# One transformer block with spatial gating, attention, memory attention and product-key experts

A Trainium2 kernel in Tile, and a series of changes to it. Each change is traced through the code, then its result is given.

Weights stream through `wtile`: a DMA fills `w`, ScalarE copies it to the float32r tile `wh`, and VectorE, with GpSimdE for some tiles, writes the remainder `wl`. The generators `dense`, `dense_t`, `u_steps` and `v_steps` accumulate wh and wl products in PSUM banks, while side generators with attention, norm and selection steps are advanced between their yields. The expert stage evaluates 224 tokens against all 16384 experts, with gates that pass through the DRAM tile `gd`, and serves the last 32 tokens by gathered rows. The list `tracks` fixes at which of the 256 main steps each of its side generators advances. Order comes from dependencies recorded on tile accesses, from slot releases in the pools `big` (7), `mid` (8), `stream`, `small` and the three PSUM pools, and from `issue_after` edges.

## The inputs

The reference program's inputs, by name, type and shape:

~~~text
x: float32 [1, 256, 2048]
mem: float32 [1, 256, 2048]
g_mix: float32 [1, 2048]
w_in: float32 [1, 2048, 9216]
sg_ln_g: float32 [1, 1024]
sg_ln_b: float32 [1, 1024]
sg_w_s: float32 [1, 4, 128, 128]
sg_b_s: float32 [1, 4, 128]
att_rel_bias: float32 [1, 8, 257]
w_up_a: float32 [1, 1024, 2048]
w_up_b: float32 [1, 1024, 2048]
w_out: float32 [1, 2048, 2048]
g_mem_q: float32 [1, 2048]
g_mem_kv: float32 [1, 2048]
mem_w_q: float32 [1, 2048, 2048]
mem_w_kv: float32 [1, 2048, 4096]
mem_w_o: float32 [1, 2048, 2048]
g_ffn: float32 [1, 2048]
peer_w_q: float32 [1, 2048, 2048]
peer_sub_keys: float32 [1, 2, 128, 128]
peer_u: float32 [1, 16384, 2048]
peer_v: float32 [1, 16384, 2048]
g_final: float32 [2048]
~~~

## The kernel

This version passes the check below.

~~~python
from contextlib import ExitStack, nullcontext
from itertools import chain
import concourse.bass as bass
import concourse.tile as tile
from concourse import mybir
from concourse._compat import with_exitstack
from concourse.masks import make_identity
F32 = mybir.dt.float32
F32R = mybir.dt.float32r
F16 = mybir.dt.float16
U32 = mybir.dt.uint32
AF = mybir.ActivationFunctionType
ALU = mybir.AluOpType
AX = mybir.AxisListType
P = 128
S = 256
D = 2048
NK = D // P
EPS = 1e-6
NEG = -1e30
LOW = -3.0e38
TOPK = 16
HEADS = 8
GSCALE = 32768.0
TB = 8
SP = 32
T = S - SP
NG = P // SP
@with_exitstack
def block_kernel(ctx: ExitStack, tc: tile.TileContext, a: dict, out: bass.AP):
    nc = tc.nc
    const = ctx.enter_context(tc.tile_pool(name="const", bufs=1))
    stream = ctx.enter_context(tc.tile_pool(name="stream", bufs=2))
    big = ctx.enter_context(tc.tile_pool(name="big", bufs=7))
    mid = ctx.enter_context(tc.tile_pool(name="mid", bufs=8))
    small = ctx.enter_context(tc.tile_pool(name="small", bufs=2))
    ps_acc = ctx.enter_context(tc.tile_pool(name="ps_acc", bufs=4, space=bass.MemoryType.PSUM))
    ps_t = ctx.enter_context(tc.tile_pool(name="ps_t", bufs=2, space=bass.MemoryType.PSUM))
    dram = ctx.enter_context(tc.tile_pool(name="dram", bufs=1, space=bass.MemoryType.DRAM))
    ps_m = ctx.enter_context(tc.tile_pool(name="ps_m", bufs=2, space=bass.MemoryType.PSUM))
    def X(shape, dtype, name):
        return big.tile(shape, dtype, tag="X", name=name)
    def M(shape, dtype, name):
        return mid.tile(shape, dtype, tag="M", name=name)
    def acc(name):
        return ps_acc.tile([P, 512], F32, tag="acc", name=name)
    def pst(name):
        return ps_t.tile([P, 512], F32, tag="pst", name=name)
    def psm(name):
        return ps_m.tile([P, 512], F32, tag="psm", name=name)
    h = X([P, 2, D], F32, "h")
    def load_x(f):
        fs = slice(f * 512, (f + 1) * 512)
        nc.sync.dma_start(h[:, :, fs], a["x"].rearrange("(b p) d -> p b d", b=2)[:, :, fs])
    load_x(0)
    ident = const.tile([P, P], F32, tag="ident", name="ident")
    make_identity(nc, ident)
    gcols = const.tile([P, 4, NK], F32, tag="gcols", name="gcols")
    nc.scalar.dma_start(gcols, a["g_cols"])
    iota = const.tile([P, P], F32, tag="iota", name="iota")
    nc.gpsimd.iota(iota, [[1, P]], base=0, channel_multiplier=0, allow_small_or_imprecise_dtypes=True)
    iotax = const.tile([P, P, 2], F16, tag="iotax", name="iotax")
    nc.gpsimd.iota(iotax, [[1, P], [0, 2]], base=0, channel_multiplier=0, allow_small_or_imprecise_dtypes=True)
    mhalf = const.tile([P, 2], F32, tag="mhalf", name="mhalf")
    nc.vector.memset(mhalf, -0.5)
    n_w = [0]
    last_split = [None]
    def wtile(src, pool=0, parts=1):
        n_w[0] += 1
        w = stream.tile([P, D], F32, tag="w", name=f"w{n_w[0]}", bufs=3)
        nc.sync.dma_start(w, src)
        wh = stream.tile([P, D], F32R, tag="wh", name=f"wh{n_w[0]}")
        wl = stream.tile([P, D], F32R, tag="wl", name=f"wl{n_w[0]}")
        n = D // parts
        for i in range(parts):
            c = slice(i * n, (i + 1) * n)
            with tc.issue_after(after[-1]) if parts == 4 else nullcontext():
                nc.scalar.copy(wh[:, c], w[:, c])
            if not pool:
                last_split[0] = nc.vector.tensor_tensor(wl[:, c], w[:, c], wh[:, c].bitcast(F32), op=ALU.subtract).ins
        if pool:
            for e, c in ((nc.vector, slice(0, D - pool)), (nc.gpsimd, slice(D - pool, D))):
                i = e.tensor_tensor(wl[:, c], w[:, c], wh[:, c].bitcast(F32), op=ALU.subtract).ins
                if e is nc.vector:
                    last_split[0] = i
        return wh, wl
    def split(dst_h, dst_l, src):
        nc.scalar.copy(dst_h, src)
        nc.vector.tensor_tensor(dst_l, src, dst_h.bitcast(F32), op=ALU.subtract)
    def dense(name, src, g, xT, nkc, done):
        po = [acc(f"{name}_{b}") for b in range(2)]
        for kc in range(nkc):
            wh, wl = wtile(src[g, kc])
            wh = wh.rearrange("p (k f) -> p k f", k=4)
            wl = wl.rearrange("p (k f) -> p k f", k=4)
            steps = [(kc * 4 + k, k, b, slice(b * P, (b + 1) * P)) for k in range(4) for b in range(2)]
            for kk, k, b, t in steps:
                for x in range(2):
                    nc.tensor.matmul(po[b], xT[x][:, kk, t], wh[:, k, :], start=(kk + x == 0), stop=False)
            for kk, k, b, t in steps:
                nc.tensor.matmul(po[b], xT[0][:, kk, t], wl[:, k, :], start=False, stop=(kk == nkc * 4 - 1))
            if kc == nkc - 1:
                for b in range(2):
                    done(b, po[b])
            yield
    def dense_t(name, src, g, xT, nkc, done, parts=1, ahead=None):
        po = [acc(f"{name}_{f}") for f in range(4)]
        last = nkc * 4 - 1
        for kc in range(nkc):
            wh, wl = wtile(src[g, kc], 0, parts)
            if ahead:
                next(ahead, None)
            wh = wh.rearrange("p (k f) -> p k f", k=4)
            wl = wl.rearrange("p (k f) -> p k f", k=4)
            ks = [(f, k) for k in range(4) for f in range(4)] if parts == 4 else [(f, k) for f in range(4) for k in range(4)]
            for f, k in ks:
                fs = slice(f * P, (f + 1) * P)
                kk = kc * 4 + k
                nc.tensor.matmul(po[f], wh[:, k, fs], xT.both(kk), start=(kk == 0), stop=False)
            for f, k in ks:
                fs = slice(f * P, (f + 1) * P)
                kk = kc * 4 + k
                nc.tensor.matmul(po[f][:, 0:S], wl[:, k, fs], xT[0][:, kk, :], start=False, stop=(kk == last))
                if kk == last:
                    def add(dst, ps=po[f]):
                        nc.scalar.copy(dst, ps[:, S : 2 * S])
                        nc.vector.tensor_tensor(dst, ps[:, 0:S], dst, op=ALU.add)
                    done(f, add)
            yield
    def run(main, side=(), every=1, after=0):
        side = iter(side)
        for i, _ in enumerate(main):
            if i >= after and (i - after) % every == every - 1:
                next(side, None)
    def new_ssq(name):
        return small.tile([P, 2, 4], F32, tag="ssq", name=f"ssq_{name}", bufs=2)
    def sumsq(src, b, f, ssq):
        junk = small.tile([P, 512], F32, tag="junk", name="junk", bufs=1)
        nc.scalar.activation(junk, src[:, b, f * 512 : (f + 1) * 512], AF.Square, accum_out=ssq[:, b, f : f + 1])
    def rstd_of(ssq, name, r=None):
        if r is None:
            r = small.tile([P, 2], F32, tag="rstd", name=f"rstd_{name}", bufs=4)
        nc.vector.tensor_reduce(r, ssq, axis=AX.X, op=ALU.add)
        nc.vector.tensor_scalar(r, r, 1.0 / D, EPS, op0=ALU.mult, op1=ALU.add)
        nc.gpsimd.tensor_tensor(r, r, mhalf, op=ALU.pow)
        return r
    def transpose_split(src, k0, nk, dst, name, gi=None, n=S):
        for kp in range(nk // 2):
            pt = pst(f"pt_{name}_{k0}_{kp}")
            for kk in range(2):
                k = kp * 2 + kk
                for b in range(2):
                    nc.tensor.transpose(
                        pt[:, kk * S + b * P : kk * S + (b + 1) * P], src[:, b, k * P : (k + 1) * P], ident
                    )
            k = k0 + 2 * kp
            if gi is None:
                split(dst[0][:, k : k + 2, :], dst[1][:, k : k + 2, :], pt.rearrange("p (k t) -> p k t", k=2))
                continue
            for kk in range(2):
                g = gcols[:, gi, k + kk : k + kk + 1]
                ps = pt[:, kk * S : kk * S + n]
                last = nc.scalar.activation(dst[0][:, k + kk, :], ps, AF.Copy, scale=g).ins
                nc.vector.scalar_tensor_tensor(
                    dst[1][:, k + kk, :], ps, g, dst[0][:, k + kk, :].bitcast(F32), op0=ALU.mult, op1=ALU.subtract
                )
        return last if gi is not None else None
    class Both:
        def __init__(self, name, n=S):
            self.tiles = [X([P, NK // 2, 2, n], F32R, f"{name}{i}") for i in range(2)]
        def both(self, k):
            return self.tiles[k // 8][:, k % 8].rearrange("p e t -> p (e t)")
        def __getitem__(self, i):
            return Part(self, i)
    class Part:
        def __init__(self, of, i):
            self.of, self.i = of, i
        def __getitem__(self, at):
            p, k, t = at
            if isinstance(k, slice):
                return self.of.tiles[k.start // 8][p, k.start % 8 : (k.stop - 1) % 8 + 1, self.i, t]
            return self.of.tiles[k // 8][p, k % 8, self.i, t]
    def norm_steps(name, src, r, gi, dst, n=S):
        xn = X([P, 2, D], F32, f"xn_{name}")
        for q in range(4):
            f = slice(q * 512, (q + 1) * 512)
            for b in range(2):
                nc.scalar.activation(xn[:, b, f], src[:, b, f], AF.Copy, scale=r[:, b : b + 1])
            transpose_split(xn[:, :, f], 4 * q, 4, dst, name, gi, n)
            yield
    def bcast_rows(dst, src_row):
        nc.gpsimd.dma_start(dst, src_row.partition_broadcast(P))
    ssq = new_ssq("x")
    xT = Both("x")
    after = []
    def x_steps():
        for q in range(4):
            if q:
                load_x(q)
            after.append(transpose_split(h[:, :, q * 512 : (q + 1) * 512], 4 * q, 4, xT, "x", 0))
            yield
    x_side = x_steps()
    next(x_side)
    def stat_steps():
        for f in range(4):
            with tc.issue_after(after[-1]):
                for b in range(2):
                    sumsq(h, b, f, ssq)
            yield
        rstd_of(ssq, "x", rx)
        nc.vector.tensor_scalar(rq, rx, float(P) ** -0.5, None, op0=ALU.mult)
        dg = M([P, 3, P], F32, "dg")
        nc.gpsimd.memset(dg[:, 2, :], 1.0)
        ps = psm("ps_rbc")
        for b in range(2):
            nc.vector.tensor_scalar(dg[:, b, :], ident, rx[:, b : b + 1], None, op0=ALU.mult)
            nc.tensor.matmul(ps[:, b * P : (b + 1) * P], dg[:, 2, :], dg[:, b, :], start=True, stop=True)
        nc.vector.tensor_copy(rbc, ps[:, 0:S])
        yield
    rx = small.tile([P, 2], F32, tag="rx", name="rx", bufs=1)
    rq = small.tile([P, 2], F32, tag="rq", name="rq", bufs=1)
    rbc = small.tile([P, S], F32, tag="rbc", name="rbc", bufs=1)
    qk = X([P, 2, HEADS, S], F32, "qk")
    vv = X([P, 2, 2, 1024], F32, "vv")
    def qk_done(i):
        def done(f, add):
            o = qk[:, i // 2, (i % 2) * 4 + f, :]
            add(o)
            if i >= 2:
                nc.vector.tensor_tensor(o, o, rbc, op=ALU.mult)
        return done
    def vv_done(s, i, func):
        def done(b, ps):
            nc.scalar.activation(vv[:, s, b, i * 512 : (i + 1) * 512], ps, func, scale=rx[:, b : b + 1])
        return done
    scs = []
    def score_steps():
        for hp in range(HEADS // 2):
            bias = M([P, 2, 384], F32, f"bias{hp}")
            nc.gpsimd.dma_start(bias, a["rel"][:, 2 * hp : 2 * hp + 2, :])
            sc = M([P, 2, 384], F32, f"sc{hp}")
            scs.append(sc)
            for e in range(2):
                hd = 2 * hp + e
                ps = psm(f"ps_sc{hd}")
                nc.tensor.matmul(ps[:, 0:P], qk[:, 0, hd, 0:P], qk[:, 1, hd, 0:P], start=True, stop=True)
                nc.tensor.matmul(ps[:, P : P + S], qk[:, 0, hd, P:S], qk[:, 1, hd, :], start=True, stop=True)
                for b, sl in ((0, slice(0, P)), (1, slice(P, 384))):
                    nc.vector.scalar_tensor_tensor(
                        sc[:, e, sl], ps[:, sl], rq[:, b : b + 1], bias[:, e, sl], op0=ALU.mult, op1=ALU.add
                    )
            nc.vector.memset(sc[0:64, :, 64:128], NEG)
            nc.vector.memset(sc[0:64, :, 320:384], NEG)
            st = small.tile([P, 3, 2, 2], F32, tag="ast", name=f"ast{hp}")
            nc.vector.tensor_reduce(st[:, 0, :, 0], sc[:, :, 0:P], axis=AX.X, op=ALU.max)
            nc.vector.tensor_reduce(st[:, 0, :, 1], sc[:, :, P:384], axis=AX.X, op=ALU.max)
            nc.vector.tensor_scalar(st[:, 0], st[:, 0], -1.0, None, op0=ALU.mult)
            for e in range(2):
                for b, sl in ((0, slice(0, P)), (1, slice(P, 384))):
                    nc.scalar.activation(
                        sc[:, e, sl], sc[:, e, sl], AF.Exp, bias=st[:, 0, e, b : b + 1],
                        accum_out=st[:, 1, e, b : b + 1],
                    )
            nc.vector.reciprocal(st[:, 2], st[:, 1])
            for b, sl, n in ((0, slice(0, P), P), (1, slice(P, 384), S)):
                nc.vector.tensor_tensor(
                    sc[:, :, sl], sc[:, :, sl], st[:, 2, :, b].unsqueeze(2).to_broadcast([P, 2, n]), op=ALU.mult
                )
            yield
    yB = X([P, 2, HEADS, S], F32R, "yB")
    def pv_steps():
        for hd in range(HEADS):
            sc = scs[hd // 2][:, hd % 2, :]
            pt = pst(f"pt_at{hd}")
            for c in range(3):
                nc.tensor.transpose(pt[:, c * P : (c + 1) * P], sc[:, c * P : (c + 1) * P], ident)
            pT = small.tile([P, 384], F32, tag="junk", name=f"pT{hd}", bufs=1)
            nc.scalar.copy(pT, pt[:, 0:384])
            yield
            ps = psm(f"ps_pv{hd}")
            hs = slice(hd * P, (hd + 1) * P)
            nc.tensor.matmul(ps[:, 0:S], vv[:, 0, 0, hs], pT[:, 0:S], start=True, stop=False)
            nc.tensor.matmul(ps[:, P:S], vv[:, 0, 1, hs], pT[:, S:384], start=False, stop=True)
            split(yB[:, 0, hd, :], yB[:, 1, hd, :], ps[:, 0:S])
            if hd % 2:
                yield
    w_in = a["w_in"]
    side = ()
    for i in range(4):
        run(dense_t(f"qk{i}", w_in, 4 + i, xT, 4, qk_done(i), 2 if i else 4, None if i else x_side), side)
        if i == 0:
            side = stat_steps()
    side = score_steps()
    for i in range(2):
        run(dense(f"va{i}", w_in, 8 + i, xT, 4, vv_done(0, i, AF.Copy)), side, 2)
    side = pv_steps()
    for i in range(2):
        run(dense(f"sv{i}", w_in, 2 + i, xT, 4, vv_done(1, i, AF.Gelu)), side, 1, 2 - 2 * i)
    lng = M([P, 1024], F32, "lng")
    bcast_rows(lng, a["sg_ln_g"])
    lnb = M([P, 1024], F32, "lnb")
    bcast_rows(lnb, a["sg_ln_b"])
    lst = small.tile([P, 2, 2, 6], F32, tag="lst", name="lst", bufs=1)
    lmv = small.tile([P, 2, 2], F32, tag="lmv", name="lmv", bufs=1)
    lrs = small.tile([P, 2], F32, tag="lrs", name="lrs", bufs=1)
    for b in range(2):
        for i in range(2):
            nc.vector.bn_stats(lst[:, b, i, :], vv[:, 1, b, i * 512 : (i + 1) * 512])
        nc.vector.bn_aggr(lmv[:, b, :], lst[:, b, :, :])
    nc.vector.tensor_scalar(lrs, lmv[:, :, 1], EPS, None, op0=ALU.add)
    nc.gpsimd.tensor_tensor(lrs, lrs, mhalf, op=ALU.pow)
    for b in range(2):
        v = vv[:, 1, b, :]
        nc.vector.tensor_scalar(v, v, lmv[:, b, 0:1], lrs[:, b : b + 1], op0=ALU.subtract, op1=ALU.mult)
        nc.vector.tensor_tensor(v, v, lng, op=ALU.mult)
        nc.vector.tensor_tensor(v, v, lnb, op=ALU.add)
    uT = X([P, 8, S], F32, "uT")
    def u_done(i):
        def done(f, add):
            u = uT[:, i * 4 + f, :]
            add(u)
            nc.vector.tensor_tensor(u, u, rbc, op=ALU.mult)
            nc.scalar.activation(u, u, AF.Gelu)
        return done
    for i in range(2):
        run(dense_t(f"su{i}", w_in, i, xT, 4, u_done(i)), side)
    run(side)
    wsT = M([P, 4, P], F32, "wsT")
    nc.gpsimd.dma_start(wsT, a["w_sT"])
    nc.gpsimd.memset(wsT[64:128, :, 0:64], 0.0)
    bs = M([P, 4, P], F32, "bs")
    bcast_rows(bs.rearrange("p g i -> p (g i)"), a["b_s"])
    yA = X([P, 2, 8, S], F32R, "yA")
    def spatial_steps():
        for g in range(4):
            ps = psm(f"ps_sg{g}")
            for e in range(2):
                c = slice((2 * g + e) * P, (2 * g + e + 1) * P)
                for b in range(2):
                    o = (e * 2 + b) * P
                    nc.tensor.matmul(ps[:, o : o + P], vv[:, 1, b, c], wsT[:, g, :], start=True, stop=True)
            y = small.tile([P, 4, P], F32, tag="junk", name=f"y{g}", bufs=1)
            nc.vector.tensor_tensor(
                y,
                ps.rearrange("p (n i) -> p n i", n=4),
                bs[:, g, :].unsqueeze(1).to_broadcast([P, 4, P]),
                op=ALU.add,
            )
            y2 = y.rearrange("p (e b) i -> p e (b i)", e=2)
            nc.vector.tensor_tensor(y2, y2, uT[:, 2 * g : 2 * g + 2, :], op=ALU.mult)
            split(yA[:, 0, 2 * g : 2 * g + 2, :], yA[:, 1, 2 * g : 2 * g + 2, :], y2)
            yield
    side = spatial_steps()
    mT = None
    for f in range(4):
        sg = [M([P, 2, 512], F32, f"sg{f}{i}") for i in range(2)]
        def gate_done(i):
            def done(b, ps):
                nc.scalar.activation(sg[i][:, b, :], ps, AF.Sigmoid, scale=rx[:, b : b + 1])
            return done
        def up_done(i):
            def done(b, ps):
                nc.vector.tensor_tensor(sg[i][:, b, :], ps, sg[i][:, b, :], op=ALU.mult)
                if i == 1:
                    nc.vector.tensor_tensor(sg[0][:, b, :], sg[0][:, b, :], sg[1][:, b, :], op=ALU.add)
            return done
        for i in range(2):
            run(dense(f"g{i}{f}", w_in, 10 + 4 * i + f, xT, 4, gate_done(i)), side)
        for i, (y, w) in enumerate(((yA, "w_up_a"), (yB, "w_up_b"))):
            run(dense(f"u{i}{f}", a[w], f, (y[:, 0], y[:, 1]), 2, up_done(i)), side)
        if mT is None:
            mT = Both("m")
        def merged_steps(f=f, src=sg[0]):
            transpose_split(src, 4 * f, 4, mT, "m")
            yield
        side = merged_steps()
    def residual(name, w, xT_, ssq_, sides, keep=None):
        for f in range(4):
            fs = slice(f * 512, (f + 1) * 512)
            def done(b, ps):
                nc.vector.tensor_tensor(h[:, b, fs], h[:, b, fs], ps, op=ALU.add)
                sumsq(h, b, f, ssq_)
                if keep is not None:
                    nc.gpsimd.dma_start(keep[b * P : (b + 1) * P, fs], h[:, b, fs])
            run(dense(f"{name}{f}", w, f, xT_, 4, done), sides(f))
    def raw_steps(name, f, dst, gi):
        transpose_split(h[:, :, f * 512 : (f + 1) * 512], 4 * f, 4, dst, name, gi)
        yield
    mem = X([P, 2, D], F32, "mem")
    for b in range(2):
        nc.gpsimd.dma_start(mem[:, b, :], a["mem"][b * P : (b + 1) * P, :])
    ssm = new_ssq("mem")
    for b in range(2):
        for f in range(4):
            sumsq(mem, b, f, ssm)
    rm = rstd_of(ssm, "mem")
    ssq = new_ssq("h1")
    memT, hT = None, None
    first = side
    def sides(f):
        nonlocal memT, hT
        if f == 0:
            return first
        if f == 1:
            return ()
        if f == 2:
            memT = Both("mem")
            return norm_steps("mem", mem, rm, 2, memT)
        return ()
    residual("wo", a["w_out"], mT, ssq, sides)
    hT = Both("hq")
    def hq_steps():
        for f in range(4):
            transpose_split(h[:, :, f * 512 : (f + 1) * 512], 4 * f, 4, hT, "hq", 1)
            yield
    rh = rstd_of(ssq, "hq")
    nrh = small.tile([P, 2, 2], F32, tag="nrh", name="nrh", bufs=1)
    for i in range(2):
        nc.vector.tensor_scalar(nrh[:, i, :], rh, (1.0 - 2.0 * i) * 512.0 ** -0.5, None, op0=ALU.mult)
    kT = (X([P, NK, S], F32R, "kTh"), X([P, NK, S], F32R, "kTl"))
    sums = {}
    def add_split(f, add, dst_h, dst_l):
        if f == 0:
            sums[0] = M([P, 4, S], F32, "sum")
        add(sums[0][:, f, :])
        split(dst_h, dst_l, sums[0][:, f, :])
    side = hq_steps()
    for i in range(4):
        def done(f, add, i=i):
            add_split(f, add, kT[0][:, i * 4 + f, :], kT[1][:, i * 4 + f, :])
        run(dense_t(f"mk{i}", a["mem_w_kv"], i, memT, 4, done), side)
    pTs = []
    def product(o, ah, al, bh, bl, start, stop):
        nc.tensor.matmul(o, ah, bh, start=start, stop=False)
        nc.tensor.matmul(o, ah, bl, start=False, stop=False)
        nc.tensor.matmul(o, al, bh, start=False, stop=stop)
    def mem_score(hd, qh):
        ps = psm(f"ps_ms{hd}")
        for b in range(2):
            for f in range(4):
                t, k = slice(b * P, (b + 1) * P), hd * 4 + f
                product(
                    ps[:, b * S : (b + 1) * S], qh[0][:, f, t], qh[1][:, f, t], kT[0][:, k, :], kT[1][:, k, :],
                    f == 0, f == 3,
                )
        st = small.tile([P, 3, 2], F32, tag="mst", name=f"mst{hd}")
        nc.vector.tensor_reduce(st[:, 0], ps.rearrange("p (b m) -> p b m", b=2), axis=AX.X, op=ALU.max)
        nc.vector.tensor_tensor(st[:, 0], st[:, 0], nrh[:, 1, :], op=ALU.mult)
        pr = M([P, 2, S], F32, f"pr{hd}")
        for b in range(2):
            nc.scalar.activation(
                pr[:, b, :], ps[:, b * S : (b + 1) * S], AF.Exp, bias=st[:, 0, b : b + 1],
                scale=nrh[:, 0, b : b + 1], accum_out=st[:, 1, b : b + 1],
            )
        nc.vector.reciprocal(st[:, 2], st[:, 1])
        for b in range(2):
            nc.vector.tensor_scalar(pr[:, b, :], pr[:, b, :], st[:, 2, b : b + 1], None, op0=ALU.mult)
        yield
        yield
        pt = pst(f"pt_m{hd}")
        for m in range(2):
            for b in range(2):
                nc.tensor.transpose(
                    pt[:, m * S + b * P : m * S + (b + 1) * P], pr[:, b, m * P : (m + 1) * P], ident
                )
        pT = M([P, 2, 2, S], F32R, f"pT{hd}")
        split(pT[:, 0], pT[:, 1], pt.rearrange("p (m t) -> p m t", m=2))
        pTs.append(pT)
        yield
    side = ()
    for hd in range(4):
        qh = [M([P, 4, S], F32R, f"mq{hd}{i}") for i in range(2)]
        def done(f, add, qh=qh):
            add_split(f, add, qh[0][:, f, :], qh[1][:, f, :])
        run(dense_t(f"mq{hd}", a["mem_w_q"], hd, hT, 4, done), side)
        side = mem_score(hd, qh)
    mV = (X([P, 2, D], F32R, "mVh"), X([P, 2, D], F32R, "mVl"))
    oT = None
    def mem_pv(hd):
        for j in range(2):
            ps = psm(f"ps_o{hd}_{j}")
            for e in range(2):
                f = hd * 4 + j * 2 + e
                for m in range(2):
                    v = slice(f * P, (f + 1) * P)
                    product(
                        ps[:, e * S : (e + 1) * S], mV[0][:, m, v], mV[1][:, m, v], pTs[hd][:, 0, m, :],
                        pTs[hd][:, 1, m, :], m == 0, m == 1,
                    )
            f = hd * 4 + j * 2
            split(oT[0][:, f : f + 2, :], oT[1][:, f : f + 2, :], ps.rearrange("p (e t) -> p e t", e=2))
            yield
    for i in range(4):
        def done(b, ps, i=i):
            fs = slice(i * 512, (i + 1) * 512)
            split(mV[0][:, b, fs], mV[1][:, b, fs], ps)
        run(dense(f"mv{i}", a["mem_w_kv"], 4 + i, memT, 4, done), side)
        if oT is None:
            oT = Both("o")
        side = mem_pv(i)
    ssq = new_ssq("h2")
    gT_ = None
    first = side
    def sides(f):
        nonlocal gT_
        if f == 0:
            return first
        if gT_ is None:
            gT_ = Both("hf")
        return raw_steps("hf", f - 1, gT_, 3)
    hd = dram.tile([S, D], F32, tag="hd", name="hd")
    residual("mo", a["mem_w_o"], oT, ssq, sides, hd)
    rf_ = rstd_of(ssq, "ffn")
    skT = M([P, 2, P], F32, "skT")
    nc.gpsimd.dma_start(skT, a["sub_keysT"])
    i1T = const.tile([P, S], F16, tag="i1T", name="i1T")
    i2T = const.tile([P, S], F16, tag="i2T", name="i2T")
    gT = small.tile([P, 2, S], F16, tag="rbc", name="gT", bufs=1)
    top = M([P, 2, 2, 2 * HEADS, TOPK], F32, "top")
    ts_ = [top[:, b, 0] for b in range(2)]
    ti_ = [top[:, b, 1] for b in range(2)]
    def top16(val, idx, src):
        nc.vector.max(val[:, 0:8], src)
        nc.vector.max_index(idx[:, 0:8], val[:, 0:8], src)
        nc.vector.match_replace(src, val[:, 0:8], src, LOW)
        nc.vector.max(val[:, 8:16], src)
        nc.vector.max_index(idx[:, 8:16], val[:, 8:16], src)
    def key_steps(i, qh):
        for b in range(2):
            ps = psm(f"ps_s{i}_{b}")
            for f in range(4):
                nc.tensor.matmul(
                    ps[:, f * P : (f + 1) * P], qh[:, f, b * P : (b + 1) * P], skT[:, f % 2, :], start=True, stop=True
                )
            sc = M([P, 4, P], F32, f"psc{i}_{b}")
            nc.scalar.activation(sc.rearrange("p f n -> p (f n)"), ps, AF.Copy, scale=rf_[:, b : b + 1])
            ti32 = small.tile([P, 4, TOPK], U32, tag="ti32", name=f"ti32_{i}_{b}")
            for f in range(4):
                top16(ts_[b][:, 4 * i + f, :], ti32[:, f, :], sc[:, f, :])
                if f == 1:
                    yield
            nc.vector.tensor_copy(ti_[b][:, 4 * i : 4 * i + 4, :], ti32)
            yield
    aT = Both("a", T)
    side = raw_steps("hf", 3, gT_, 3)
    norm = norm_steps("ffn", h, rf_, 3, aT, T)
    for i in range(4):
        qh = M([P, 4, S], F32, f"pqT{i}")
        def done(f, add, qh=qh):
            add(qh[:, f, :])
        def both(first=side):
            first = iter(first)
            for n in range(4):
                if n == 2:
                    next(norm)
                else:
                    next(first, None)
                if n == 3:
                    next(first, None)
                yield
        run(dense_t(f"pq{i}", a["peer_w_q"], i, gT_, 4, done), both())
        side = key_steps(i, qh)
    def select_steps(b):
        sel = M([P, 8, HEADS, TOPK], F32, f"sel{b}")
        gate, bc = sel[:, 0], sel[:, 1].bitcast(U32)
        for q in range(4):
            cand = M([P, 2, TOPK, TOPK], F32, f"cand{b}{q}")
            v = ts_[b][:, 4 * q : 4 * q + 4, :].rearrange("p (h s) r -> p h s r", s=2)
            nc.vector.tensor_tensor(
                cand,
                v[:, :, 0, :].unsqueeze(3).to_broadcast([P, 2, TOPK, TOPK]),
                v[:, :, 1, :].unsqueeze(2).to_broadcast([P, 2, TOPK, TOPK]),
                op=ALU.add,
            )
            for e in range(2):
                hd = 2 * q + e
                top16(gate[:, hd, :], bc[:, hd, :], cand[:, e].rearrange("p r s -> p (r s)"))
                yield
        gs = small.tile([P, 2, HEADS], F32, tag="gs", name=f"gs{b}", bufs=1)
        nc.vector.tensor_scalar(gs[:, 0], gate[:, :, 0], -1.0, None, op0=ALU.mult)
        nc.vector.tensor_tensor(
            gate, gate, gs[:, 0].unsqueeze(2).to_broadcast([P, HEADS, TOPK]), op=ALU.add
        )
        nc.scalar.activation(gate, gate, AF.Exp)
        nc.vector.tensor_reduce(gs[:, 1], gate, axis=AX.X, op=ALU.add)
        nc.vector.reciprocal(gs[:, 0], gs[:, 1])
        nc.vector.tensor_tensor(
            gate, gate, gs[:, 0].unsqueeze(2).to_broadcast([P, HEADS, TOPK]), op=ALU.mult
        )
        rc = sel[:, 2:4].bitcast(U32)
        nc.vector.tensor_scalar(rc[:, 0], bc, 4, None, op0=ALU.logical_shift_right)
        nc.vector.tensor_scalar(rc[:, 1], bc, 15, None, op0=ALU.bitwise_and)
        rf = sel[:, 4:6]
        nc.vector.tensor_copy(rf, rc)
        ii = sel[:, 6:8]
        iv = ti_[b].rearrange("p (h s) r -> p h s r", s=2)
        yield
        for s in range(2):
            for hq in range(4):
                hs = slice(2 * hq, 2 * hq + 2)
                oh = M([P, 2, TOPK, TOPK], F32, f"oh{b}{s}{hq}")
                sh = [P, 2, TOPK, TOPK]
                nc.vector.tensor_tensor(
                    oh,
                    rf[:, s, hs, :].unsqueeze(3).to_broadcast(sh),
                    iota[:, 0:TOPK].unsqueeze(1).unsqueeze(1).to_broadcast(sh),
                    op=ALU.is_equal,
                )
                nc.vector.tensor_tensor(oh, oh, iv[:, hs, s, :].unsqueeze(2).to_broadcast(sh), op=ALU.mult)
                nc.vector.tensor_reduce(ii[:, s, hs, :], oh, axis=AX.X, op=ALU.add)
                yield
        if b == 1:
            ex = M([P, 2, P], F32, "ex")
            nc.vector.scalar_tensor_tensor(
                ex[:, 1], ii[:, 0].rearrange("p h r -> p (h r)"), float(P), ii[:, 1].rearrange("p h r -> p (h r)"),
                op0=ALU.mult, op1=ALU.add,
            )
            nc.vector.tensor_copy(ex[:, 0].bitcast(U32), ex[:, 1])
            nc.vector.tensor_copy(ex[:, 1], gate.rearrange("p h r -> p (h r)"))
            for g in range(NG):
                nc.gpsimd.dma_start(sx[g * SP : (g + 1) * SP], ex[P - SP : P, :, g * SP : (g + 1) * SP])
        pt = pst(f"pt_sel{b}")
        nc.tensor.transpose(pt[:, 0:P], ii[:, 0].rearrange("p h r -> p (h r)"), ident)
        nc.tensor.transpose(pt[:, P : 2 * P], ii[:, 1].rearrange("p h r -> p (h r)"), ident)
        nc.tensor.transpose(pt[:, 2 * P : 3 * P], gate.rearrange("p h r -> p (h r)"), ident)
        n = min(P, T - b * P)
        t = slice(b * P, b * P + n)
        nc.vector.tensor_copy(i1T[:, t], pt[:, 0:n])
        nc.vector.tensor_copy(i2T[:, t], pt[:, P : P + n])
        nc.vector.tensor_scalar(gT[:, 0, t], pt[:, 2 * P : 2 * P + n], GSCALE, None, op0=ALU.mult)
        nc.vector.scalar_tensor_tensor(
            gT[:, 1, t], pt[:, 2 * P : 2 * P + n], GSCALE, gT[:, 0, t], op0=ALU.mult, op1=ALU.subtract
        )
        yield
    sx = small.tile([P, 2, SP], F32, tag="sx", name="sx", bufs=1)
    act = small.tile([P, SP], F32, tag="act", name="act", bufs=1)
    hx = None
    bufs, gates = [], []
    def rows_of(src, k):
        g = bufs[k % 2]
        nc.gpsimd.indirect_dma_start(
            g, None, src, bass.IndirectOffsetOnAxis(sx[:, 0, k : k + 1].bitcast(U32), 0)
        )
        return g
    def sparse_input():
        two = [X([P, 2, D], F32, f"rows{i}") for i in range(2)]
        bufs.extend((two[0][:, 1], two[1][:, 0]))
        gates.append(two[1][:, 1, 0 : 8 * T].rearrange("p (b j t) -> p b j t", j=8, t=16))
        xs, gb = two[0][:, 0], bufs[1]
        rs = small.tile([P, 1], F32, tag="rs", name="rs", bufs=1)
        bcast_rows(gb, a["g_ffn"])
        for g in range(NG):
            p = slice(g * SP, (g + 1) * SP)
            nc.gpsimd.dma_start(xs[p], hd[T:S])
            nc.gpsimd.dma_start(rs[p], rf_[P - SP : P, 1:2])
        yield
        with tc.issue_after(last_split[0]):
            nc.vector.scalar_tensor_tensor(xs, xs, rs, gb, op0=ALU.mult, op1=ALU.mult)
        yield xs
    def sparse_steps(xs):
        for k in range(SP):
            g = rows_of(a["peer_u"], k)
            with tc.issue_after(last_split[0]):
                nc.vector.tensor_tensor_reduce(
                    g, g, xs, 1.0, 0.0, op0=ALU.mult, op1=ALU.add, accum_out=act[:, k : k + 1]
                )
            if k % 8 == 7:
                ks = slice(k - 7, k + 1)
                nc.scalar.activation(act[:, ks], act[:, ks], AF.Gelu)
                nc.vector.tensor_tensor(act[:, ks], act[:, ks], sx[:, 1, ks], op=ALU.mult)
            yield
        y = xs
        for k in range(SP):
            g = rows_of(a["peer_v"], k)
            ak = act[:, k : k + 1]
            with tc.issue_after(last_split[0]):
                if k == 0:
                    nc.vector.tensor_scalar(y, g, ak, None, op0=ALU.mult)
                else:
                    nc.vector.scalar_tensor_tensor(y, g, ak, y, op0=ALU.mult, op1=ALU.add)
            yield
        fold = small.tile([P, P], F32, tag="junk", name="fold", bufs=1)
        nc.gpsimd.memset(fold, 0.0)
        for g in range(NG):
            p = slice(g * SP, (g + 1) * SP)
            nc.gpsimd.tensor_copy(fold[p, P - SP : P], ident[p, p])
        for ds in range(4):
            fs = slice(ds * 512, (ds + 1) * 512)
            ps = psm(f"ps_fold{ds}")
            nc.tensor.matmul(ps, fold, y[:, fs], start=True, stop=True)
            nc.vector.tensor_tensor(hx[:, 1, fs], hx[:, 1, fs], ps, op=ALU.add)
        yield
    pd = dram.tile([4, P, 16, T], F32, tag="pd", name="pd")
    ptiles = {}
    def u_steps(q):
        for j in range(32 * q, 32 * q + 32):
            if j % 16 == 0:
                ptiles[j // 16] = X([P, 16, T], F32, f"P{j // 16}")
            po = acc(f"u{j}")
            wh, wl = wtile(a["peer_uT"][j], 512 if j < 46 else 0)
            wh = wh.rearrange("p (k i) -> p k i", k=NK)
            wl = wl.rearrange("p (k i) -> p k i", k=NK)
            for k in range(NK):
                nc.tensor.matmul(po[:, 0 : 2 * T], wh[:, k, :], aT.both(k), start=(k == 0), stop=False)
            for k in range(NK):
                nc.tensor.matmul(po[:, 0:T], wl[:, k, :], aT.tiles[k // 8][:, k % 8, 0], start=False, stop=(k == NK - 1))
            pre = ptiles[j // 16][:, j % 16, :]
            nc.scalar.copy(pre, po[:, T : 2 * T])
            nc.vector.tensor_tensor(pre, po[:, 0:T], pre, op=ALU.add)
            nc.scalar.activation(pre, pre, AF.Gelu)
            if j % 16 == 15 and j < 64:
                nc.gpsimd.dma_start(pd[j // 16], ptiles.pop(j // 16))
            yield
    gd = dram.tile([P, 16, T // 16, 8, 16], F32, tag="gd", name="gd")
    def gate_steps():
        def onehots(t0):
            sh = [P, TB // 2, P, 2]
            def rows(v):
                return v[:, t0 : t0 + TB].rearrange("p (g t) -> p g t", t=2).unsqueeze(2).to_broadcast(sh)
            oe = M([P, 2] + sh[1:], F16, f"oe_{t0}")
            o1, eq = oe[:, 0], oe[:, 1]
            o2 = M([P, 2] + sh[1:], F16, f"o2_{t0}")
            for o, i in ((o1, i1T), (eq, i2T)):
                nc.vector.tensor_tensor(o, iotax.unsqueeze(1).to_broadcast(sh), rows(i), op=ALU.is_equal)
            for e in range(2):
                nc.vector.tensor_tensor(o2[:, e], eq, rows(gT[:, e]), op=ALU.mult)
            return o1, o2
        two = X([P, 2, P, 16], F32, "gs")
        made = [onehots(0)]
        yield
        made.append(onehots(TB))
        yield
        for t0 in range(0, T, TB):
            gs = two[:, t0 // 16 % 2]
            o1, o2 = made.pop(0)
            for q in range(2):
                ps = psm(f"ps_g{t0}_{q}")
                for n in range(4):
                    t = 4 * q + n
                    for i in range(2):
                        nc.tensor.matmul(
                            ps[:, n * P : (n + 1) * P],
                            o1[:, t // 2, :, t % 2],
                            o2[:, i, t // 2, :, t % 2],
                            start=(i == 0),
                            stop=(i == 1),
                        )
                g = ps.rearrange("p (t j) -> p j t", t=4)
                t = t0 % 16 + 4 * q
                nc.scalar.activation(gs[:, :, t : t + 4], g, AF.Copy, scale=1.0 / GSCALE)
            if t0 % 16 == 8:
                nc.gpsimd.dma_start(gd[:, :, t0 // 16], gs.rearrange("p (b j) t -> p b j t", b=16))
            if t0 + 2 * TB < T:
                made.append(onehots(t0 + 2 * TB))
            yield
    parts = {}
    def prep_steps(c):
        if c not in ptiles:
            ptiles[c] = X([P, 16, T], F32, f"P{c}b")
            nc.gpsimd.dma_start(ptiles[c], pd[c])
        pt = ptiles[c]
        g = gates[0]
        for b in range(3):
            if b > 0:
                with tc.issue_after(last_split[0]):
                    for j in range(8):
                        pv = pt[:, 8 * b - 8 + j, :].rearrange("p (b t) -> p b t", t=16)
                        nc.vector.tensor_tensor(pv, pv, g[:, :, j, :], op=ALU.mult)
            if b < 2:
                nc.gpsimd.dma_start(g, gd[:, 2 * c + b])
            yield
        for e in range(4):
            for i in range(2):
                ahl = M([P, 2, 2, T], F32R, f"a{c}_{e}{i}")
                j = 4 * e + 2 * i
                split(ahl[:, :, 0, :], ahl[:, :, 1, :], pt[:, j : j + 2, :])
                parts[c, 2 * e + i] = ahl
            yield
    ssq_f = new_ssq("final")
    yT = None
    gf = None
    order = [4, 5, 6, 7, 0, 1, 2, 3]
    def v_steps(q):
        nonlocal gf, hx, yT
        for n in range(2 * q, 2 * q + 2):
            c = order[n]
            if n == 0:
                yT = X([P, NK, T], F32, "yT")
            if n == 6:
                hx = X([P, 2, D], F32, "hx")
                for b in range(2):
                    nc.gpsimd.dma_start(hx[:, b, :], hd[b * P : (b + 1) * P, :])
            if n == 7:
                gf = X([P, D], F32, "gf")
                bcast_rows(gf, a["g_final"])
            nxt = prep_steps(order[n + 1]) if n in (0, 2, 3, 4, 5, 6) else iter(())
            for ds in range(4):
                kinds = (pst, pst, psm, psm) if ds % 2 and n < 7 else (acc,) * 4
                po = [kind(f"v{c}_{ds}_{f}") for f, kind in enumerate(kinds)]
                for e in range(4):
                    wh, wl = wtile(a["peer_vP"][((2 * c + e // 2) * 4 + ds) * 2 + e % 2])
                    wh = wh.rearrange("p (j f) -> p j f", j=4)
                    wl = wl.rearrange("p (j f) -> p j f", j=4)
                    al = [parts[c, 2 * e + j // 2][:, j % 2] for j in range(4)]
                    for f in range(4):
                        for j in range(4):
                            nc.tensor.matmul(
                                po[f][:, 0 : 2 * T], wh[:, j, f * P : (f + 1) * P],
                                al[j].rearrange("p e t -> p (e t)"), start=(e == 0 and j == 0), stop=False,
                            )
                    for f in range(4):
                        for j in range(4):
                            nc.tensor.matmul(
                                po[f][:, 0:T], wl[:, j, f * P : (f + 1) * P], al[j][:, 0, :],
                                start=False, stop=(e == 3 and j == 3),
                            )
                        if e == 3:
                            y = yT[:, ds * 4 + f, :]
                            if n == 0:
                                nc.scalar.copy(y, po[f][:, T : 2 * T])
                            else:
                                nc.vector.tensor_tensor(y, po[f][:, T : 2 * T], y, op=ALU.add)
                            nc.vector.tensor_tensor(y, po[f][:, 0:T], y, op=ALU.add)
                    if ds == 3 or (ds, e) in ((1, 0), (1, 3), (2, 2)):
                        next(nxt, None)
                    yield
                if n == 7:
                    fs = slice(ds * 512, (ds + 1) * 512)
                    for b in range(2):
                        m = min(P, T - b * P)
                        pt = pst(f"pt_y{ds}_{b}")
                        for f in range(4):
                            nc.tensor.transpose(
                                pt[0:m, f * P : (f + 1) * P], yT[:, ds * 4 + f, b * P : b * P + m], ident
                            )
                        nc.vector.tensor_tensor(hx[0:m, b, fs], hx[0:m, b, fs], pt[0:m, :], op=ALU.add)
                        sumsq(hx, b, ds, ssq_f)
                        if ds < 3:
                            nc.vector.tensor_tensor(hx[:, b, fs], hx[:, b, fs], gf[:, fs], op=ALU.mult)
    def run_spread(main, n_main, side, n_side):
        done = 0
        for i, _ in enumerate(main):
            due = n_side if i >= n_main - 1 else (i + 1) * n_side // n_main
            while done < due:
                next(side, None)
                done += 1
    def paced(steps):
        while True:
            with tc.issue_after(last_split[0]):
                if next(steps, steps) is steps:
                    return
            yield
    xs = []
    def sparse_all():
        yield from sparse_steps(xs[0])
    def input_steps():
        for x in sparse_input():
            xs.append(x)
            yield
        xs.pop(0)
    main = chain(u_steps(0), u_steps(1), u_steps(2), v_steps(0), u_steps(3), v_steps(1), v_steps(2), v_steps(3))
    tracks = [
        (paced(chain(side, select_steps(1), select_steps(0))), 0, 46, 4 + 18 + 18),
        (input_steps(), 28, 46, 3),
        (paced(gate_steps()), 46, 90, T // TB + 2),
        (sparse_all(), 70, 238, 2 * SP + 1),
        (prep_steps(order[0]), 91, 96, 7),
        (prep_steps(order[2]), 152, 160, 7),
    ]
    done = [0] * len(tracks)
    for i, _ in enumerate(main):
        for n, (steps, lo, hi, of) in enumerate(tracks):
            due = 0 if i < lo else min(of, (i + 1 - lo) * of // (hi - lo))
            while done[n] < due:
                next(steps, None)
                done[n] += 1
    r = rstd_of(ssq_f, "final")
    for f in range(4):
        fs = slice(f * 512, (f + 1) * 512)
        for b in range(2):
            o, rb = hx[:, b, fs], r[:, b : b + 1]
            if f == 3:
                nc.vector.scalar_tensor_tensor(o, o, rb, gf[:, fs], op0=ALU.mult, op1=ALU.mult)
            elif b == 1:
                nc.scalar.activation(o, o, AF.Copy, scale=rb)
            else:
                nc.vector.tensor_scalar(o, o, rb, None, op0=ALU.mult)
            nc.sync.dma_start(out[b * P : (b + 1) * P, fs], o)
def _layouts(i):
    import numpy as np
    def rows(w):
        k, n = w.shape
        t = w.reshape(k // 512, 4, P, n // 512, 512).transpose(3, 0, 2, 1, 4)
        return np.ascontiguousarray(t).reshape(n // 512, k // 512, P, D)
    arr = {}
    arr["x"] = i["x"][0]
    arr["mem"] = i["mem"][0]
    g = np.stack([i[n][0] for n in ("g_mix", "g_mem_q", "g_mem_kv", "g_ffn")])
    arr["g_cols"] = np.ascontiguousarray(g.reshape(4, NK, P).transpose(2, 0, 1))
    for n in ("w_in", "w_up_a", "w_up_b", "w_out", "mem_w_q", "mem_w_kv", "mem_w_o", "peer_w_q"):
        arr[n] = rows(i[n][0])
    arr["sg_ln_g"] = i["sg_ln_g"][0]
    arr["sg_ln_b"] = i["sg_ln_b"][0]
    arr["w_sT"] = np.ascontiguousarray(i["sg_w_s"][0].transpose(2, 0, 1))
    arr["b_s"] = i["sg_b_s"][0].reshape(512)
    q, k = np.arange(S)[:, None], np.arange(S)[None, :]
    rel = i["att_rel_bias"][0][:, np.clip(q - k, -128, 128) + 128]
    rel = np.concatenate([rel[:, :P, :P], rel[:, P:, :]], axis=2)
    arr["rel"] = np.ascontiguousarray(rel.transpose(1, 0, 2))
    arr["sub_keysT"] = np.ascontiguousarray(i["peer_sub_keys"][0].transpose(2, 0, 1))
    u = i["peer_u"][0].reshape(P, P, NK, P).transpose(1, 3, 2, 0)
    arr["peer_uT"] = np.ascontiguousarray(u).reshape(P, P, D)
    v = i["peer_v"][0].reshape(P, 16, 2, 4, 4, 512).transpose(1, 4, 2, 0, 3, 5)
    arr["peer_vP"] = np.ascontiguousarray(v).reshape(P, P, D)
    arr["peer_u"] = i["peer_u"][0]
    arr["peer_v"] = i["peer_v"][0]
    arr["g_ffn"] = i["g_ffn"][0]
    arr["g_final"] = i["g_final"]
    return arr
def kernel(**inputs):
    import numpy as np
    import concourse.bacc as bacc
    from concourse.bass_utils import run_bass_kernel_spmd
    arrays = _layouts({n: np.asarray(v) for n, v in inputs.items()})
    nc = bacc.Bacc("TRN2", target_bir_lowering=False, num_devices=1)
    a = {
        n: nc.dram_tensor(f"in_{n}", v.shape, mybir.dt.from_np(v.dtype), kind="ExternalInput").ap()
        for n, v in arrays.items()
    }
    out = nc.dram_tensor("out_0", (S, D), F32, kind="ExternalOutput").ap()
    with tile.TileContext(nc) as tc:
        block_kernel(tc, a, out)
    r = run_bass_kernel_spmd(nc, [{f"in_{n}": v for n, v in arrays.items()}], core_ids=[0])
    return r.results[0]["out_0"].reshape(1, S, D)
~~~

## The check

Each version is built for the chip and then run in the instruction-level simulator with its race detector on. The run must end, and the outputs must be finite and agree with the reference within bounds. A version can fail by a data race (a PSUM bank conflict among them), a semaphore race, a deadlock, NaN or inf, wrong values, a read of memory that it has not written, or a refusal by the build. The simulator fills memory that was never written with NaN and refuses most reads of bytes that still belong to an earlier tile. Tile gives a tile its slot at its first write; tiles of one tag take their slots in the order in which the code first writes them, while other ready work may be reordered; a deadlock over slots is found when the kernel is built.

## Change 1, to the kernel above

~~~diff
--- before.py
+++ after.py
@@ -93,12 +93,14 @@
             wh, wl = wtile(src[g, kc])
             wh = wh.rearrange("p (k f) -> p k f", k=4)
             wl = wl.rearrange("p (k f) -> p k f", k=4)
-            steps = [(kc * 4 + k, k, b, slice(b * P, (b + 1) * P)) for k in range(4) for b in range(2)]
-            for kk, k, b, t in steps:
-                for x in range(2):
-                    nc.tensor.matmul(po[b], xT[x][:, kk, t], wh[:, k, :], start=(kk + x == 0), stop=False)
-            for kk, k, b, t in steps:
-                nc.tensor.matmul(po[b], xT[0][:, kk, t], wl[:, k, :], start=False, stop=(kk == nkc * 4 - 1))
+            for k in range(4):
+                kk = kc * 4 + k
+                for b in range(2):
+                    t = slice(b * P, (b + 1) * P)
+                    xh, xl = xT[0][:, kk, t], xT[1][:, kk, t]
+                    nc.tensor.matmul(po[b], xh, wh[:, k, :], start=(kk == 0), stop=False)
+                    nc.tensor.matmul(po[b], xl, wh[:, k, :], start=False, stop=False)
+                    nc.tensor.matmul(po[b], xh, wl[:, k, :], start=False, stop=(kk == nkc * 4 - 1))
             if kc == nkc - 1:
                 for b in range(2):
                     done(b, po[b])
@@ -117,9 +119,6 @@
                 fs = slice(f * P, (f + 1) * P)
                 kk = kc * 4 + k
                 nc.tensor.matmul(po[f], wh[:, k, fs], xT.both(kk), start=(kk == 0), stop=False)
-            for f, k in ks:
-                fs = slice(f * P, (f + 1) * P)
-                kk = kc * 4 + k
                 nc.tensor.matmul(po[f][:, 0:S], wl[:, k, fs], xT[0][:, kk, :], start=False, stop=(kk == last))
                 if kk == last:
                     def add(dst, ps=po[f]):
@@ -697,12 +696,11 @@
             if j % 16 == 0:
                 ptiles[j // 16] = X([P, 16, T], F32, f"P{j // 16}")
             po = acc(f"u{j}")
-            wh, wl = wtile(a["peer_uT"][j], 512 if j < 46 else 0)
+            wh, wl = wtile(a["peer_uT"][j], 512 if q < 2 else 0)
             wh = wh.rearrange("p (k i) -> p k i", k=NK)
             wl = wl.rearrange("p (k i) -> p k i", k=NK)
             for k in range(NK):
                 nc.tensor.matmul(po[:, 0 : 2 * T], wh[:, k, :], aT.both(k), start=(k == 0), stop=False)
-            for k in range(NK):
                 nc.tensor.matmul(po[:, 0:T], wl[:, k, :], aT.tiles[k // 8][:, k % 8, 0], start=False, stop=(k == NK - 1))
             pre = ptiles[j // 16][:, j % 16, :]
             nc.scalar.copy(pre, po[:, T : 2 * T])
@@ -725,14 +723,13 @@
             for e in range(2):
                 nc.vector.tensor_tensor(o2[:, e], eq, rows(gT[:, e]), op=ALU.mult)
             return o1, o2
-        two = X([P, 2, P, 16], F32, "gs")
-        made = [onehots(0)]
+        made = onehots(0)
         yield
-        made.append(onehots(TB))
-        yield
+        gs = None
         for t0 in range(0, T, TB):
-            gs = two[:, t0 // 16 % 2]
-            o1, o2 = made.pop(0)
+            if t0 % 16 == 0:
+                gs = [M([P, 64, 16], F32, f"gs{t0}_{e}") for e in range(2)]
+            o1, o2 = made
             for q in range(2):
                 ps = psm(f"ps_g{t0}_{q}")
                 for n in range(4):
@@ -747,11 +744,17 @@
                         )
                 g = ps.rearrange("p (t j) -> p j t", t=4)
                 t = t0 % 16 + 4 * q
-                nc.scalar.activation(gs[:, :, t : t + 4], g, AF.Copy, scale=1.0 / GSCALE)
+                for e in range(2):
+                    nc.scalar.activation(
+                        gs[e][:, :, t : t + 4], g[:, e * 64 : (e + 1) * 64, :], AF.Copy, scale=1.0 / GSCALE
+                    )
             if t0 % 16 == 8:
-                nc.gpsimd.dma_start(gd[:, :, t0 // 16], gs.rearrange("p (b j) t -> p b j t", b=16))
-            if t0 + 2 * TB < T:
-                made.append(onehots(t0 + 2 * TB))
+                for e in range(2):
+                    nc.gpsimd.dma_start(
+                        gd[:, 8 * e : 8 * e + 8, t0 // 16], gs[e].rearrange("p (b j) t -> p b j t", b=8)
+                    )
+            if t0 + TB < T:
+                made = onehots(t0 + TB)
             yield
     parts = {}
     def prep_steps(c):
@@ -862,9 +865,9 @@
     tracks = [
         (paced(chain(side, select_steps(1), select_steps(0))), 0, 46, 4 + 18 + 18),
         (input_steps(), 28, 46, 3),
-        (paced(gate_steps()), 46, 90, T // TB + 2),
-        (sparse_all(), 70, 238, 2 * SP + 1),
-        (prep_steps(order[0]), 91, 96, 7),
+        (paced(gate_steps()), 46, 84, T // TB + 1),
+        (sparse_all(), 50, 238, 2 * SP + 1),
+        (prep_steps(order[0]), 88, 96, 7),
         (prep_steps(order[2]), 152, 160, 7),
     ]
     done = [0] * len(tracks)
~~~

The change puts each wl matmul beside its wh matmul in dense, dense_t and u_steps, moves the gate staging gs from X to M tiles with a shorter onehots lookahead, and shifts three tracks and the GpSimd split bound. Two things are to be checked: whether the eight M slots serve gs and onehots in first-write order, and whether gd is written before prep_steps(order[0]) reads it.

Each `gs` tile `[P, 64, 16]` fills 4096 bytes per partition, and so does each `oe` and `o2`. First writes run oe_0, o2_0, gs0_0, gs0_1, oe_8, o2_8, oe_16, o2_16, gs16_0. `made = onehots(t0 + TB)` follows the matmuls that read the previous pair, so at any first write at most one onehots pair and one gs pair, four of eight slots, still have readers ahead. `select_steps(0)` ends at i = 45 and the `ahl` tiles begin at i = 92, so every slot wait points back in the code.

`gate_steps` yields 1 + 28 = 29 times, and its track asks for 29 by i = 83. Every second trip, t0 = 8 to 216, stores both halves of one of the 14 blocks of `gd`. `prep_steps(order[0])` first reads `gd[:, 8]` at i = 89, behind those stores.

In the merged loops `start` is true once per bank, on the first wh product, and wl products add. With `q < 2`, VectorE covers columns 0 to 1535 of `wl`, GpSimdE the other 512.

Verdict: it passes the check.

Result: the version passed the check.

## Change 2, on top of change 1

~~~diff
--- before.py
+++ after.py
@@ -804,19 +804,16 @@
                     wh, wl = wtile(a["peer_vP"][((2 * c + e // 2) * 4 + ds) * 2 + e % 2])
                     wh = wh.rearrange("p (j f) -> p j f", j=4)
                     wl = wl.rearrange("p (j f) -> p j f", j=4)
-                    al = [parts[c, 2 * e + j // 2][:, j % 2] for j in range(4)]
                     for f in range(4):
+                        fs = slice(f * P, (f + 1) * P)
                         for j in range(4):
+                            first, last = e == 0 and j == 0, e == 3 and j == 3
+                            ahl = parts[c, 2 * e + j // 2][:, j % 2]
                             nc.tensor.matmul(
-                                po[f][:, 0 : 2 * T], wh[:, j, f * P : (f + 1) * P],
-                                al[j].rearrange("p e t -> p (e t)"), start=(e == 0 and j == 0), stop=False,
+                                po[f][:, 0 : 2 * T], wh[:, j, fs], ahl.rearrange("p e t -> p (e t)"),
+                                start=first, stop=False,
                             )
-                    for f in range(4):
-                        for j in range(4):
-                            nc.tensor.matmul(
-                                po[f][:, 0:T], wl[:, j, f * P : (f + 1) * P], al[j][:, 0, :],
-                                start=False, stop=(e == 3 and j == 3),
-                            )
+                            nc.tensor.matmul(po[f][:, 0:T], wl[:, j, fs], ahl[:, 0, :], start=False, stop=last)
                         if e == 3:
                             y = yT[:, ds * 4 + f, :]
                             if n == 0:
~~~

The change merges the two matmul loops in v_steps, so each wl product follows its wh product, and looks up each parts slice inside the loop. Two things are to be checked: whether each po[f] is cleared once and complete before yT takes it, and whether the slots of parts, pst and psm are released in an order that prep_steps and ps_fold can follow.

`first` is true for one product per `po[f]`, the wh product at e = 0, j = 0, which writes all 448 columns. Over four e and four j, `po[f]` takes 32 products, and the `if e == 3:` block follows the j loop of its own f, so all 32 precede the reads into `yT`. The Trainium skill's page "PSUM — Partial Sum Buffer" confines a clear to the bank written, and each `po[f]` is its own 2 KiB bank.

At ds = 3, `next(nxt, None)` follows the f loop, when `parts[c, 2 * e]` and its neighbour have had their last reads; two M slots come free for that step's two `ahl` tiles. `ps_fold0` comes at i = 237, which is n = 6, ds = 3, e = 1, while `po[2]` and `po[3]` hold both psm slots. It waits for the `yT` adds at i = 239. Those need `wh`, `wl` and `parts`, while the fold result goes to `hx`, so the matmuls of e = 2 and e = 3 pass it as ready work. `pt_y` asks for pst at n = 7, after the same adds.

Verdict: it passes the check.

Result: the version passed the check.

## Change 3, to the kernel above

~~~diff
--- before.py
+++ after.py
@@ -801,19 +801,16 @@
                     wh, wl = wtile(a["peer_vP"][((2 * c + e // 2) * 4 + ds) * 2 + e % 2])
                     wh = wh.rearrange("p (j f) -> p j f", j=4)
                     wl = wl.rearrange("p (j f) -> p j f", j=4)
-                    al = [parts[c, 2 * e + j // 2][:, j % 2] for j in range(4)]
                     for f in range(4):
+                        fs = slice(f * P, (f + 1) * P)
                         for j in range(4):
+                            first, last = e == 0 and j == 0, e == 3 and j == 3
+                            ahl = parts[c, 2 * e + j // 2][:, j % 2]
                             nc.tensor.matmul(
-                                po[f][:, 0 : 2 * T], wh[:, j, f * P : (f + 1) * P],
-                                al[j].rearrange("p e t -> p (e t)"), start=(e == 0 and j == 0), stop=False,
+                                po[f][:, 0 : 2 * T], wh[:, j, fs], ahl.rearrange("p e t -> p (e t)"),
+                                start=first, stop=False,
                             )
-                    for f in range(4):
-                        for j in range(4):
-                            nc.tensor.matmul(
-                                po[f][:, 0:T], wl[:, j, f * P : (f + 1) * P], al[j][:, 0, :],
-                                start=False, stop=(e == 3 and j == 3),
-                            )
+                            nc.tensor.matmul(po[f][:, 0:T], wl[:, j, fs], ahl[:, 0, :], start=False, stop=last)
                         if e == 3:
                             y = yT[:, ds * 4 + f, :]
                             if n == 0:
~~~

The change issues each wl matmul in v_steps directly after the matching wh matmul and replaces the list al with a lookup per j. Two things are to be checked: whether po[f] holds all its products when yT is updated inside the f loop, and whether the M slots of parts[c, ...] come free in the order in which prep_steps writes the next chunk's tiles.

In the f loop, each j issues a wh product into `po[f][:, 0 : 2 * T]` and a wl product into `po[f][:, 0:T]`. `ahl` is a `[P, 2, T]` slice of `parts[c, 2 * e + j // 2]`, so j = 0, 1 read tile 2e and j = 2, 3 read tile 2e + 1. `start=first` holds for e = 0, j = 0 alone. At e = 3 the j loop of f closes its 16 wh and 16 wl products before the `yT` lines read `po[f]`; the next f writes another bank. The reads therefore depend on all 32.

`mid` has eight slots, and one chunk holds eight `ahl` tiles. Where `nxt` is a `prep_steps`, its last four calls come at ds = 3, after e has read tiles 2e and 2e + 1 for the last time; each call writes two tiles, so the count stays at eight. For n = 1 `nxt` is empty: chunk 5 is last read at i = 127, and the track of `order[2]` writes its first `ahl` at i = 156. Chunk 4's tiles are written at i = 93 to 95, after `gate_steps` has ended at i = 89.

Verdict: it passes the check.

Result: the version passed the check.

## Change 4, on top of change 2

~~~diff
--- before.py
+++ after.py
@@ -696,7 +696,7 @@
             if j % 16 == 0:
                 ptiles[j // 16] = X([P, 16, T], F32, f"P{j // 16}")
             po = acc(f"u{j}")
-            wh, wl = wtile(a["peer_uT"][j], 512 if q < 2 else 0)
+            wh, wl = wtile(a["peer_uT"][j], 512 if j < 46 else 0)
             wh = wh.rearrange("p (k i) -> p k i", k=NK)
             wl = wl.rearrange("p (k i) -> p k i", k=NK)
             for k in range(NK):
@@ -862,9 +862,9 @@
     tracks = [
         (paced(chain(side, select_steps(1), select_steps(0))), 0, 46, 4 + 18 + 18),
         (input_steps(), 28, 46, 3),
-        (paced(gate_steps()), 46, 84, T // TB + 1),
-        (sparse_all(), 50, 238, 2 * SP + 1),
-        (prep_steps(order[0]), 88, 96, 7),
+        (paced(gate_steps()), 46, 90, T // TB + 2),
+        (sparse_all(), 70, 238, 2 * SP + 1),
+        (prep_steps(order[0]), 91, 96, 7),
         (prep_steps(order[2]), 152, 160, 7),
     ]
     done = [0] * len(tracks)
~~~

The change restores the j < 46 bound for the GpSimd share of the wl split and the later bounds of the gate_steps, sparse_all and first prep_steps tracks. Two things are to be checked: whether a step count of T // TB + 2 suits the present gate_steps, filling gd before prep_steps reads it, and whether all parts of order[0] exist when v_steps(0) starts.

`gate_steps` yields once after `onehots(0)` and once in each of the 28 trips of `range(0, T, TB)`, 29 in all. The track `(46, 90, T // TB + 2)` has 43 * 30 // 44 = 29 due at i = 88, where the trip t0 = 216 stores the last of the 14 blocks of `gd`. The 30th call at i = 89 finds the generator ended: `next(steps, steps)` returns `steps`, `paced` returns, and `next(steps, None)` gives None. `prep_steps(order[0])` first reads `gd[:, 8]` at i = 91, behind every store.

`prep_steps` yields 3 + 4 = 7 times, and `91, 96, 7` makes 1, 2, 4, 5 and 7 due at i = 91 to 95. `ptiles[4]` was filled at j = 64 to 79. The eight `ahl` tiles take the eight M slots, whose gate tiles had their last readers at i = 88. Three `u_steps` fill i = 0 to 95, so `v_steps(0)` meets all keys `parts[4, 0]` to `parts[4, 7]` at i = 96.

For j < 46 VectorE writes 1536 columns of `wl` and GpSimdE 512; from 46 on VectorE writes all 2048.

Verdict: it passes the check.

Result: the version passed the check.

## Change 5, to the kernel above

~~~diff
--- before.py
+++ after.py
@@ -117,9 +117,6 @@
                 fs = slice(f * P, (f + 1) * P)
                 kk = kc * 4 + k
                 nc.tensor.matmul(po[f], wh[:, k, fs], xT.both(kk), start=(kk == 0), stop=False)
-            for f, k in ks:
-                fs = slice(f * P, (f + 1) * P)
-                kk = kc * 4 + k
                 nc.tensor.matmul(po[f][:, 0:S], wl[:, k, fs], xT[0][:, kk, :], start=False, stop=(kk == last))
                 if kk == last:
                     def add(dst, ps=po[f]):
~~~

The change merges the two matmul loops in dense_t, so each wl product is issued right after its wh product in either order of ks. Two things are to be checked: whether po[f] holds all its products when done(f, add) is called, and whether the parts == 4 call can wait on each wl piece without a circular wait against the x_side transposes and splits.

`ks` runs f outside k by default, and k outside f for `parts == 4`. In both orders the pair (f, k) issues its wh product over all 512 columns and then its wl product over `0:S`. `start=(kk == 0)` marks one wh product per `po[f]`. `kk == last` is kk = 15, met at kc = 3, k = 3; in either order the pairs k = 0, 1, 2 of that f stand before it, so 16 wh and 16 wl products precede `done(f, add)`.

With `parts == 4` a piece is D // 4 = 512 columns, exactly those of one k. The matmul of k needs the ScalarE copy and the VectorE subtract of piece k, both traced in `wtile`. The copies sit behind `after[-1]`, the last activation for q = kc: `next(x_side)` traces q = 0 before the first tile, and for kc below 3 `next(ahead, None)` traces q = kc + 1 before the matmuls of kc. Those transposes read `h` and `ident` and take two `pst` slots, which the splits into `xT` free. The chain from `wl` leads to the `w`, `h` and `gcols` loads, and its slot waits lead to matmuls of earlier tiles, so it passes no product of its own tile into `po`, whose four tiles hold the four acc slots.

Verdict: it passes the check.

Result: the version passed the check.
